# Stick-breaking attention phase: reordered PE schedule at the small units, with placed slots in `att` and per-pair loops on ACT, DVE and Pool shifted by one unit

A Trainium2 kernel in raw Bass, reviewed for correctness before it was run.

## The reference

~~~python
import jax, jax.numpy as jnp
from jax import lax
import numpy as np
D_MODEL = 1024
BATCH = 1
SEQ = 1024
DEPTH = 2
N_MIXERS = 2
N_LRU_LAYERS = (DEPTH + 1) // 2
N_SB_LAYERS = DEPTH // 2
LRU_HEADS = max(4, D_MODEL // 64)
LRU_BLOCK = max(16, (((4 * D_MODEL) // 3) // LRU_HEADS) // 16 * 16)
LRU_WIDTH = LRU_HEADS * LRU_BLOCK
LRU_C = 8.0
CONV_WIDTH = 4
SB_HEAD_DIM = 64
SB_HEADS = max(4, D_MODEL // SB_HEAD_DIM)
SB_WIDTH = SB_HEADS * SB_HEAD_DIM
Q_BLOCK = 128
RMS_EPS = 1e-6
kernel_name = "hybrid_rglru_stickbreaking_trunk"
def rms_norm(x, g):
    xf = x.astype(jnp.float32)
    y = xf * lax.rsqrt(jnp.mean(xf * xf, axis=-1, keepdims=True) + RMS_EPS)
    return (y * g.astype(jnp.float32)).astype(x.dtype)
def causal_depthwise_conv(x, w, b):
    c = x.shape[-1]
    y = lax.conv_general_dilated(
        x, w[:, None, :].astype(x.dtype), window_strides=(1,),
        padding=[(CONV_WIDTH - 1, 0)], dimension_numbers=("NWC", "WIO", "NWC"),
        feature_group_count=c)
    return y + b.astype(x.dtype)
def _linear_recurrence_combine(left, right):
    a1, b1 = left
    a2, b2 = right
    return a1 * a2, a2 * b1 + b2
def rg_lru(x, w_gates, b_gates, lam):
    bsz, s, _ = x.shape
    xh = x.reshape(bsz, s, LRU_HEADS, LRU_BLOCK)
    gl = jnp.einsum("bshi,hio->bsho", xh, w_gates.astype(x.dtype)).astype(jnp.float32) + b_gates.astype(jnp.float32)
    r = jax.nn.sigmoid(gl[..., :LRU_BLOCK]).reshape(bsz, s, LRU_WIDTH)
    i = jax.nn.sigmoid(gl[..., LRU_BLOCK:]).reshape(bsz, s, LRU_WIDTH)
    log_a = LRU_C * r * jax.nn.log_sigmoid(lam.astype(jnp.float32))
    a = jnp.exp(log_a)
    mult = jnp.sqrt(-jnp.expm1(2.0 * log_a))
    bterm = mult * (i * x.astype(jnp.float32))
    _, h = lax.associative_scan(_linear_recurrence_combine, (a, bterm), axis=1)
    return h.astype(x.dtype)
def lru_mixer(h, w_in, conv_w, conv_b, w_gates, b_gates, lam, w_out):
    u = h @ w_in.astype(h.dtype)
    xb, gate = u[..., :LRU_WIDTH], u[..., LRU_WIDTH:]
    xb = causal_depthwise_conv(xb, conv_w, conv_b)
    y = rg_lru(xb, w_gates, b_gates, lam)
    return (y * jax.nn.silu(gate)) @ w_out.astype(h.dtype)
def stick_breaking_attention(q, k, v):
    s_len = q.shape[1]
    scale = SB_HEAD_DIM ** -0.5
    outs = []
    for qb in range(s_len // Q_BLOCK):
        t0 = qb * Q_BLOCK
        n_k = t0 + Q_BLOCK
        z = jnp.einsum("bthd,bshd->bhts", q[:, t0:n_k], k[:, :n_k]).astype(jnp.float32) * scale
        t_idx = t0 + jnp.arange(Q_BLOCK)[:, None]
        s_idx = jnp.arange(n_k)[None, :]
        causal = s_idx < t_idx
        log_beta = jax.nn.log_sigmoid(z)
        log_fail = jnp.where(causal, jax.nn.log_sigmoid(-z), 0.0)
        later = lax.cumsum(log_fail, axis=3, reverse=True) - log_fail
        att = jnp.where(causal, jnp.exp(log_beta + later), 0.0)
        outs.append(jnp.einsum("bhts,bshd->bthd", att.astype(v.dtype), v[:, :n_k]))
    return jnp.concatenate(outs, axis=1)
def sb_mixer(h, w_in, w_out):
    bsz, s, _ = h.shape
    u = h @ w_in.astype(h.dtype)
    q = u[..., :SB_WIDTH].reshape(bsz, s, SB_HEADS, SB_HEAD_DIM)
    k = u[..., SB_WIDTH:2 * SB_WIDTH].reshape(bsz, s, SB_HEADS, SB_HEAD_DIM)
    v = u[..., 2 * SB_WIDTH:3 * SB_WIDTH].reshape(bsz, s, SB_HEADS, SB_HEAD_DIM)
    gate = u[..., 3 * SB_WIDTH:]
    o = stick_breaking_attention(q, k, v).reshape(bsz, s, SB_WIDTH)
    return (o * jax.nn.silu(gate)) @ w_out.astype(h.dtype)
def setup_inputs(seed: int = 0) -> dict:
    key = jax.random.key(seed)
    ks = jax.random.split(key, 12)
    f32 = jnp.float32
    x = jax.random.normal(ks[0], (BATCH, SEQ, D_MODEL), f32)
    norm_g = 1.0 + 0.02 * jax.random.normal(ks[1], (DEPTH, D_MODEL), f32)
    final_norm_g = 1.0 + 0.02 * jax.random.normal(ks[2], (D_MODEL,), f32)
    lru_w_in = jax.random.normal(ks[3], (N_LRU_LAYERS, D_MODEL, 2 * LRU_WIDTH), f32) * D_MODEL ** -0.5
    lru_conv_w = jax.random.normal(ks[4], (N_LRU_LAYERS, CONV_WIDTH, LRU_WIDTH), f32) * CONV_WIDTH ** -0.5
    lru_conv_b = 0.01 * jax.random.normal(ks[5], (N_LRU_LAYERS, LRU_WIDTH), f32)
    lru_w_gates = jax.random.normal(ks[6], (N_LRU_LAYERS, LRU_HEADS, LRU_BLOCK, 2 * LRU_BLOCK), f32) * LRU_BLOCK ** -0.5
    lru_b_gates = 0.01 * jax.random.normal(ks[7], (N_LRU_LAYERS, LRU_HEADS, 2 * LRU_BLOCK), f32)
    u = jax.random.uniform(ks[8], (N_LRU_LAYERS, LRU_WIDTH), f32, minval=0.9, maxval=0.999)
    a0 = u ** (1.0 / LRU_C)
    lru_lambda = jnp.log(a0) - jnp.log1p(-a0)
    lru_w_out = jax.random.normal(ks[9], (N_LRU_LAYERS, LRU_WIDTH, D_MODEL), f32) * LRU_WIDTH ** -0.5
    sb_w_in = jax.random.normal(ks[10], (N_SB_LAYERS, D_MODEL, 4 * SB_WIDTH), f32) * D_MODEL ** -0.5
    sb_w_out = jax.random.normal(ks[11], (N_SB_LAYERS, SB_WIDTH, D_MODEL), f32) * SB_WIDTH ** -0.5
    return {"x": x, "norm_g": norm_g, "final_norm_g": final_norm_g,
            "lru_w_in": lru_w_in, "lru_conv_w": lru_conv_w, "lru_conv_b": lru_conv_b,
            "lru_w_gates": lru_w_gates, "lru_b_gates": lru_b_gates, "lru_lambda": lru_lambda,
            "lru_w_out": lru_w_out, "sb_w_in": sb_w_in, "sb_w_out": sb_w_out}
def reference(x, norm_g, final_norm_g, lru_w_in, lru_conv_w, lru_conv_b, lru_w_gates,
              lru_b_gates, lru_lambda, lru_w_out, sb_w_in, sb_w_out):
    for layer in range(DEPTH):
        h = rms_norm(x, norm_g[layer])
        j = layer // N_MIXERS
        if layer % N_MIXERS == 0:
            y = lru_mixer(h, lru_w_in[j], lru_conv_w[j], lru_conv_b[j], lru_w_gates[j],
                          lru_b_gates[j], lru_lambda[j], lru_w_out[j])
        else:
            y = sb_mixer(h, sb_w_in[j], sb_w_out[j])
        x = x + y
    return rms_norm(x, final_norm_g)
_drawn_inputs = setup_inputs
def setup_inputs(seed=0):
    import zlib
    import numpy as np
    out = dict(_drawn_inputs(seed))
    spreads = {}
    factors = {'norm_g': 3.594, 'final_norm_g': 2.784, 'lru_b_gates': 8.0}
    for name, (base, spread) in spreads.items():
        noise = np.random.default_rng([zlib.crc32(name.encode()), seed]).standard_normal(out[name].shape)
        drawn = base * np.exp(spread * noise) if base else spread * noise
        out[name] = __import__('jax').numpy.asarray(drawn.astype(out[name].dtype))
    for name, factor in factors.items():
        out[name] = (out[name] * factor).astype(out[name].dtype)
    return out
~~~

## The kernel before

This version passed the check below.

Parts that the change does not touch are left out, as marked.

~~~python
import concourse.bass as bass
from concourse import mybir
from contextlib import ExitStack
P = 128
T = 1024
D = 1024
KD = D // P
HALF = 512
LRU = 1280
LT = LRU // P
GRP = 5
EPS = 1e-6
N_IN = 2 * LT
N_GATE = N_IN + 2 * KD
PAIRS = 8
HD = 64
N_QKV = N_GATE + PAIRS
N_OUT2 = N_QKV + 3 * PAIRS
N_ALL = N_OUT2 + KD
UNITS = 16
ROUNDS = 24
SCALE = HD ** -0.5
MASKED = -1e30
Y_POOL, Y_DVE = 5, 2
PAR_G, PAR_CW, PAR_CB, PAR_BR, PAR_BI, PAR_LAM, PAR_FG = 0, 16, 56, 66, 76, 86, 96
PAR = 104
def build(nc, xT, params, weights, w_gate, kept, out):
    F32, F32R, BF16 = mybir.dt.float32, mybir.dt.float32r, mybir.dt.bfloat16
    ALU, ACT = mybir.AluOpType, mybir.ActivationFunctionType
    ctx = ExitStack()
    with ctx:
        def sb(name, shape, dt=F32):
            return ctx.enter_context(nc.sbuf_tensor(name, shape, dt))
        def sem(name):
            return ctx.enter_context(nc.semaphore(name))
# ... lines 36 to 57 left out
        with ExitStack() as turn:
            def tb(name, shape, dt=F32):
                return turn.enter_context(nc.sbuf_tensor(name, shape, dt))
# ... lines 61 to 83 left out
        ps = [ctx.enter_context(nc.psum_tensor(f"ps{i}", [P, T], F32)) for i in range(4)]
# ... lines 85 to 114 left out
        credited = [w_used, gw_lo_ready, taps_ready, conv_done, xblo_ready, gated_done, ri_done, ri_sig, lru_done,
                    x1_done, pg_done, silu_done, alo_done, av_done, o_done, x2_done]
        class Chain:
            def __init__(self, eng, s):
# ... lines 119 to 126 left out
            def leave(self, trips):
                assert self.k == self.per, (self.k, self.per)
                self.base, self.k = self.start + trips * self.per, 0
        def at(t, n=T):
            return slice(t * n, t * n + n)
        def dram_tile(src, t):
            return src[bass.ds(t, 1)].rearrange("a p n -> p (a n)")
        def y_col(c):
            return (c * T, (KD + c) * T) if c < KD else ((8 + c) * T, (10 + c) * T)
        PLAN, r = [], 0
        for u in range(UNITS):
            h, b = divmod(u, KD)
            b = KD - 1 - b if h else b
            PLAN.append((u, h, b, r, b // 4 + 1))
            r += b // 4 + 1
        assert r == ROUNDS
        FILL = [1, 1, 2, 2, 2, 2, 2, 2, 2, 2, 2, 2, 2, 0, 0, 0]
        assert sum(FILL) == 3 * KD
        Q_AT, K_AT, V_AT = 4, 8, 12
        W_HI_AT = (Q_AT + 1, K_AT + 1, V_AT + 1)
        W_LO_AT = (Q_AT + 1, K_AT + 1, V_AT + 2), (Q_AT + 2, K_AT + 2, V_AT + 3)
        SPLIT_AT, OUT_AT = (0, 0, 1, 1, 2, 2, 3), (2, 3, 5, 7, 9, 11, 12)
        def left(u):
            return T - (PLAN[u % UNITS][2] + 1) * P
        block = ctx.enter_context(nc.Block())
        @block.sync
        def _(sp):
            def load_weights(n, width=D):
                sp.wait_ge(*w_lo_ready.after(n - 1))
                sp.dma_start(w_stage[:, 0:width], dram_tile(weights, n)[:, 0:width]).then_inc(w_loaded, 16)
            sp.dma_start(par[:, :], params).then_inc(par_loaded, 16)
            for k in range(KD):
                sp.dma_start(rows[:, at(k)], xT[k]).then_inc(x_loaded[k], 16)
                if k == 1:
                    sp.dma_start(w_stage[:, :], weights[0]).then_inc(w_loaded, 16)
            load_weights(1)
            with sp.Fori(0, 2) as g:
                for j in range(GRP):
                    J = g * GRP + j
# ... lines 166 to 191 left out
            sp.wait_ge(*olo_ready.after(PAIRS - 1))
            def last_loads(dt, q, more):
                sp.wait_ge(*x2_done.after(dt - 2))
                sp.dma_start(fin_x[:, q, :], dram_tile(kept, dt)).then_inc(x1_loaded[q], 16)
# ... lines 196 to 202 left out
            for half in range(2):
                for k in (0, 1, 3, 2):
                    sp.wait_ge(*(fin_pool.after(half) if k == 3 else fin_dve.after(3 * half + k)))
                    sp.dma_start(out[2 * k:2 * k + 2].rearrange("k p n -> p k n")[:, :, at(half, HALF)],
                                 fin_out[:, 2 * k:2 * k + 2, at(half, HALF)]).then_inc(stored, 16)
            sp.wait_ge(stored, 16 * KD)
        @block.gpsimd
        def _(pool):
# ... lines 211 to 218 left out
            nc.gpsimd.affine_select(out=ident[:, :], in_=ident[:, :], compare_op=ALU.not_equal, fill=1.0,
                                    base=0, pattern=[[-1, P]], channel_multiplier=1).then_inc(consts, 1)
            pool.wait_ge(consts, 5)
            nc.gpsimd.tensor_copy(ident_b[:, :], ident[:, :]).then_inc(consts, 1)
            link(nc.gpsimd.memset(mask[:, :], 0.0))
            nc.gpsimd.affine_select(out=mask[:, :], in_=mask[:, :], compare_op=ALU.is_ge, fill=MASKED,
                                    base=-1, pattern=[[-1, P]], channel_multiplier=1).then_inc(consts, 1)
            def low(dst, src, hi):
                return nc.gpsimd.tensor_tensor(dst, src, hi.bitcast(F32), ALU.subtract)
            def weight_lo(n, m, width=D):
                pool.wait_ge(*w_hi_ready.after(n))
                low(w_lo[:, m, 0:width], w_stage[:, 0:width], w_hi[:, m, 0:width]).then_inc(w_lo_ready.sem, 1)
            for n in range(2):
                weight_lo(n, n)
            with pool.Fori(0, 2) as g:
                for j in range(GRP):
                    J = g * GRP + j
                    weight_lo(J * 2 + 2, 0)
                    pool.wait_ge(*xbhi_ready.after(J))
                    low(xb_lo[:, at(j % 3)], conv[:, j % 3, :], xb_hi[:, at(j % 3)]).then_inc(xblo_ready.sem, 1)
                    weight_lo(J * 2 + 3, 1)
                    pool.wait_ge(*gw_hi_ready.after(J))
                    low(gw_lo[:, :], gw_stage[:, :], gw_hi[:, :]).then_inc(gw_lo_ready.sem, 1)
                    pool.wait_ge(*gsig_done.after(J))
                    nc.gpsimd.tensor_tensor(gated[:, j % 3, :], gated[:, j % 3, :], rows[:, bass.ts(J, T)],
                                            ALU.mult).then_inc(gsilu_done.sem, 1)
            pool.wait_ge(*w_used.after(N_IN - 1))
            for c in range(LT - Y_DVE):
                hi, lo = y_col(c)
                if c < Y_POOL:
                    pool.wait_ge(*lru_done.after(c))
                    nc.gpsimd.tensor_copy(split[:, hi:hi + T], rows[:, at(c)]).then_inc(yhi_pool.sem, 1)
                    pool.wait_ge(*yhi_pool.after(c))
                else:
                    pool.wait_ge(*yhi_act.after(c - Y_POOL))
                low(split[:, lo:lo + T], rows[:, at(c)], split[:, hi:hi + T]).then_inc(ylo_pool.sem, 1)
            with pool.Fori(N_IN // 2 + 1, N_GATE // 2) as i:
                for m in range(2):
# ... lines 257 to 259 left out
            def silu(p, m):
                pool.wait_ge(*bsig_done.after(p))
                nc.gpsimd.tensor_tensor(rows[:, at(p) if isinstance(p, int) else bass.ts(p, T)],
                                        rows[:, at(p) if isinstance(p, int) else bass.ts(p, T)], beta[:, m, :],
                                        ALU.mult).then_inc(silu_done.sem, 1)
            weight_lo(N_GATE + 2, 0)
            weight_lo(N_GATE + 3, 1)
            silu(0, 0)
            silu(1, 1)
            with pool.Fori(1, PAIRS // 2) as i:
                for m in range(2):
                    silu(i * 2 + m, m)
                    weight_lo(i * 2 + m + N_GATE + 2, m)
            def k_lower(p, s, h):
                pool.wait_ge(*khi_done.after(p))
                own = slice(h * HD, h * HD + HD)
                low(k_low[own, s, :], proj[own, :], k_pair[own, s, h, :]).then_inc(klo_done.sem, 1)
                pool.wait_ge(*klo_done.after(2 * p + h))
            def weight_lo_half(n, m, half):
                if half == 0:
                    pool.wait_ge(*w_hi_ready.after(n))
                ins = low(w_lo[:, m, at(half, HALF)], w_stage[:, at(half, HALF)], w_hi[:, m, at(half, HALF)])
                if half == 1:
                    ins.then_inc(w_lo_ready.sem, 1)
            def attend(p, u):
                lo = left(u)
                pool.wait_ge(*scan_done.after(p * UNITS + u))
                nc.gpsimd.tensor_tensor(beta[:, u % 2, lo:T], beta[:, u % 2, lo:T], fail[:, u % 2, lo + 1:T + 1],
                                        ALU.mult).then_inc(att_done.sem, 1)
            def pair(i, s, more):
                p = i * 2 + s
                for u in range(UNITS):
                    if u + 1 < UNITS:
                        attend(p, u + 1)
                    elif more:
                        attend(p + 1, 0)
                    if more and u in (K_AT + 3, K_AT + 4):
                        pool.wait_ge(*att_done.after(p * UNITS + u + 1))
                        k_lower(p + 1, 1 - s, u - K_AT - 3)
                    for half in range(2):
                        if more and u in W_LO_AT[half]:
                            c = 3 * s + W_LO_AT[half].index(u) + N_QKV + 5
                            weight_lo_half(i * 6 + c, c % 2, half)
            weight_lo(N_QKV + 2, 0)
            pool.wait_ge(*w_lo_ready.after(N_QKV + 2))
            k_lower(0, 0, 0)
            k_lower(0, 0, 1)
            for n in range(N_QKV + 3, N_QKV + 5):
                weight_lo(n, n % 2)
            attend(0, 0)
            with pool.Fori(0, PAIRS // 2 - 1) as i:
                for s in range(2):
                    pair(i, s, True)
            pair(PAIRS // 2 - 1, 0, True)
            pair(PAIRS // 2 - 1, 1, False)
            with pool.Fori(0, KD // 2 - 1) as i:
                for m in range(2):
                    weight_lo(i * 2 + m + N_OUT2 + 2, m)
            for half in range(2):
                cols = at(half, HALF)
                pool.wait_ge(*scale_ready.after(2 + half))
                pool.wait_ge(*half_gain.after(half))
                x = rows[:, (KD - 2) * T:KD * T].rearrange("p (k n) -> p k n", k=2)[:, :, cols]
                rms = scale[:, cols].rearrange("p (a n) -> p a n", a=1).to_broadcast([P, 2, HALF])
                nc.gpsimd.tensor_tensor(fin_out[:, KD - 2:KD, cols], x, rms, ALU.mult).then_inc(fin_pool.sem, 1)
        @block.scalar
        def _(act):
            link = Chain(act, act_step)
            def weight_hi(n, m, width=D):
                act.wait_ge(w_loaded, (n + 1) * 16)
                act.wait_ge(*w_used.after(n - 2))
                nc.scalar.copy(w_hi[:, m, 0:width], w_stage[:, 0:width]).then_inc(w_hi_ready.sem, 1)
            def square(k, t):
                total, ring = sq_buf[t]
                if k >= 3:
                    act.wait_ge(*sq_added.after((KD - 1) * t + k - 3))
                dst = total if k == 0 else ring[:, k % 2, :]
                nc.scalar.activation(dst, rows[:, at(k)], ACT.Square).then_inc(sq_ready.sem, 1)
            def h_high(k, gain):
# ... lines 339 to 342 left out
            def keep_scale(t):
                act.wait_ge(*rstd_spread.after(t))
                nc.scalar.copy(scale[:, :], ps[2][:, :]).then_inc(scale_ready.sem, 1)
            act.wait_ge(par_loaded, 16)
            link(nc.scalar.activation(tiny[:, 0, :], par[:, PAR_LAM:PAR_LAM + LT], ACT.Abs))
# ... lines 348 to 370 left out
            with act.Fori(0, 2) as g:
                link.enter(g, GRP)
                for j in range(GRP):
                    J = g * GRP + j
                    weight_hi(J * 2 + 2, 0)
                    act.wait_ge(*conv_done.after(J))
                    act.wait_ge(*ri_done.after(J - 1 if j == 0 else J - 2))
                    nc.scalar.copy(xb_hi[:, at(j % 3)], conv[:, j % 3, :]).then_inc(xbhi_ready.sem, 1)
                    weight_hi(J * 2 + 3, 1)
                    act.wait_ge(*gated_done.after(J))
                    nc.scalar.activation(rows[:, bass.ts(J, T)], gated[:, j % 3, :], ACT.Sigmoid).then_inc(gsig_done.sem, 1)
                    act.wait_ge(gw_loaded, (J + 1) * 16)
                    act.wait_ge(*ri_done.after(J - 1))
                    nc.scalar.copy(gw_hi[:, :], gw_stage[:, :]).then_inc(gw_hi_ready.sem, 1)
                    if j > 0:
                        gates(J - 1, j - 1)
# ... lines 387 to 389 left out
            for c in range(Y_POOL, LT):
                act.wait_ge(*lru_done.after(c))
                hi, lo = y_col(c)
                nc.scalar.copy(split[:, hi:hi + T], rows[:, at(c)]).then_inc(yhi_act.sem, 1)
            for i in range(KD // 2):
                n = N_IN + 4 * i + 2
# ... lines 396 to 414 left out
            def gate_sigmoid(p, m):
                act.wait_ge(*pg_done.after(p))
                act.wait_ge(*silu_done.after(p - 2))
                nc.scalar.activation(beta[:, m, :], rows[:, at(p) if isinstance(p, int) else bass.ts(p, T)], ACT.Sigmoid).then_inc(bsig_done.sem, 1)
            gate_sigmoid(0, 0)
            gate_sigmoid(1, 1)
# ... lines 421 to 424 left out
            def q_high(p, s):
                act.wait_ge(*proj_done.after(p * 3))
                for h in range(2):
                    own = slice(h * HD, h * HD + HD)
                    ins = nc.scalar.copy(q_pair[own, s, h, :], proj[own, :])
                ins.then_inc(qhi_done.sem, 1)
            def k_high(p, s):
                act.wait_ge(*proj_done.after(p * 3 + 1))
                for h in range(2):
                    own = slice(h * HD, h * HD + HD)
                    ins = nc.scalar.copy(k_pair[own, s, h, :], proj[own, :])
                ins.then_inc(khi_done.sem, 1)
            def v_high(p, s):
                act.wait_ge(*vturn_done.after(p))
                nc.scalar.copy(v_pair[:, s, :, :, 0:HD], ps[0][:, :].rearrange("p (k h d) -> p k h d", k=KD, h=2)).then_inc(vhi_done.sem, 1)
            def sigmoids(p, u, free=True):
                lo = left(u)
                U = p * UNITS + u
                act.wait_ge(*z_ready.after(U))
                if free:
                    prev = PLAN[(u - 2) % UNITS]
                    act.wait_ge(*att_done.after(U - 2))
                    act.wait_ge(*turn_done.after(p * ROUNDS + (prev[3] + prev[4] - 1 - (ROUNDS if u < 2 else 0))))
                nc.scalar.activation(fail[:, u % 2, lo:T], ps[1][:, lo:T], ACT.Sigmoid, scale=-SCALE)
                nc.scalar.activation(beta[:, u % 2, lo:T], ps[1][:, lo:T], ACT.Sigmoid, scale=SCALE).then_inc(sig_done.sem, 1)
            def o_second(p, k):
                h, bank = k // 4, k % 2
                act.wait_ge(*av_done.after(p * UNITS + 2 * k + 1))
                act.wait_ge(*o_done.after(p * KD + k - 1))
                nc.scalar.copy(o_part[h * HD:h * HD + HD, :, :],
                               ps[3][HD:P, at(bank, HALF)].rearrange("p (u x n) -> p u x n", u=2, x=2)[:, :, 0, :]).then_inc(opart_done.sem, 1)
            def o_high(p):
                act.wait_ge(*o_done.after(p * KD + KD - 1))
                nc.scalar.copy(h_hi[:, at(p)], rows[:, at(p)]).then_inc(ohi_ready.sem, 1)
            def pair(i, s, more):
                p = i * 2 + s
                for u, h, b, r, n in PLAN:
                    act.wait_ge(*av_done.after(p * UNITS + u - 1))
                    for x in range(n):
                        cnt, bank = min(4, b + 1 - 4 * x), (r + x) % 2
                        act.wait_ge(*turn_done.after(p * ROUNDS + r + x))
                        nc.scalar.copy(att[:, 4 * x:4 * x + cnt, 0, :],
                                       ps[2][:, bank * HALF:bank * HALF + cnt * P].rearrange("p (k n) -> p k n", k=cnt)).then_inc(ahi_done.sem, 1)
                    if u + 2 < UNITS:
                        sigmoids(p, u + 2)
                    elif more:
                        sigmoids(p + 1, u + 2 - UNITS)
                    if u % 2 == 0 and u > 0:
                        o_second(p, u // 2 - 1)
                    if more and u == Q_AT + 1:
                        q_high(p + 1, 1 - s)
                    if more and u == K_AT + 1:
                        k_high(p + 1, 1 - s)
                    if more and u in W_HI_AT:
                        c = 3 * s + W_HI_AT.index(u) + N_QKV + 5
                        weight_hi(i * 6 + c, c % 2)
                    if more and u == V_AT + 2:
                        v_high(p + 1, 1 - s)
                    if u == UNITS - 1:
                        o_second(p, KD - 1)
                    if not more and u == 0:
                        act.wait_ge(*w_used.after(N_OUT2 - 1))
                    for c in range(PAIRS - 1):
                        if not more and u == SPLIT_AT[c]:
                            o_high(c)
            q_high(0, 0)
            weight_hi(N_QKV + 2, 0)
            k_high(0, 0)
            weight_hi(N_QKV + 3, 1)
            weight_hi(N_QKV + 4, 0)
            v_high(0, 0)
            sigmoids(0, 0, False)
            sigmoids(0, 1, False)
            with act.Fori(0, PAIRS // 2 - 1) as i:
                for s in range(2):
                    pair(i, s, True)
            pair(PAIRS // 2 - 1, 0, True)
            pair(PAIRS // 2 - 1, 1, False)
            o_high(PAIRS - 1)
            for dt in range(KD - 1):
                if dt < KD - 2:
                    weight_hi(N_OUT2 + dt + 2, dt % 2)
                act.wait_ge(*x2_done.after(dt))
                square(dt, 2)
                nc.scalar.activation(rows[:, at(dt)], rows[:, at(dt)], ACT.Copy, scale=par[:, PAR_FG + dt:PAR_FG + dt + 1]).then_inc(gain_done.sem, 1)
            act.wait_ge(*sq_added.after(3 * KD - 6))
            for half in range(2):
                x2 = rows[:, (KD - 1) * T + half * HALF:(KD - 1) * T + half * HALF + HALF]
                act.wait_ge(*half_x2.after(half))
                nc.scalar.activation(fin_sq[:, 1, at(half, HALF)], x2, ACT.Square).then_inc(half_sq.sem, 1)
                nc.scalar.activation(x2, x2, ACT.Copy, scale=par[:, PAR_FG + KD - 1:PAR_FG + KD]).then_inc(half_gain.sem, 1)
                act.wait_ge(*sums_done.after(2 + half))
                tok = slice(half * KD // 2, (half + 1) * KD // 2)
                nc.scalar.activation(rstd[:, tok], ps[3][:, tok], ACT.Sqrt, bias=eps[:, :], scale=1.0 / D).then_inc(root_done.sem, 1)
                act.wait_ge(*rstd_spread.after(2 + half))
                nc.scalar.copy(scale[:, at(half, HALF)], ps[2][:, at(half, HALF)]).then_inc(scale_ready.sem, 1)
        @block.vector
        def _(dve):
# ... lines 523 to 536 left out
            nc.vector.tensor_scalar(kappa2, kappa, -2.0, None, ALU.mult).then_inc(decay_ready, 1)
            def low(dst, src, hi):
                return nc.vector.tensor_tensor(dst, src, hi.bitcast(F32), ALU.subtract)
            def add_square(k, t):
# ... lines 541 to 570 left out
            with dve.Fori(0, 2) as g:
                link.enter(g, GRP * 8)
                for j in range(GRP):
                    J = g * GRP + j
# ... lines 575 to 598 left out
            for c in range(LT - Y_DVE, LT):
                dve.wait_ge(*yhi_act.after(c - Y_POOL))
                hi, lo = y_col(c)
                low(split[:, lo:lo + T], rows[:, at(c)], split[:, hi:hi + T]).then_inc(ylo_dve.sem, 1)
            dve.wait_ge(*ylo_pool.after(LT - Y_DVE - 1))
            dve.wait_ge(*ylo_dve.after(Y_DVE - 1))
# ... lines 605 to 640 left out
            def v_low(p, s):
                dve.wait_ge(*vhi_done.after(p))
                low(v_pair[:, s, :, :, HD:P], ps[0][:, :].rearrange("p (k h d) -> p k h d", k=KD, h=2),
                    v_pair[:, s, :, :, 0:HD]).then_inc(vlo_done.sem, 1)
            def products(p, u):
                lo = left(u)
                dve.wait_ge(*sig_done.after(p * UNITS + u))
                keys = fail[:, u % 2, lo:T][:, ::-1]
                nc.vector.tensor_tensor_scan(keys, keys, zero[:, :].to_broadcast([P, T - lo]), 1.0, ALU.mult, ALU.add).then_inc(scan_done.sem, 1)
            def o_lower(p):
                dve.wait_ge(*ohi_ready.after(p))
                low(h_lo[:, at(p)], rows[:, at(p)], h_hi[:, at(p)]).then_inc(olo_ready.sem, 1)
            def o_join(p, k):
                h, bank = k // 4, k % 2
                own = slice(h * HD, h * HD + HD)
                v_hi = ps[3][0:HD, at(bank, HALF)].rearrange("p (u x n) -> p u x n", u=2, x=2)
                part = o_part[own, :, :]
                dve.wait_ge(*opart_done.after(p * KD + k))
                link(nc.vector.tensor_tensor(part, v_hi[:, :, 1, :], part, ALU.add))
                link(nc.vector.tensor_tensor(part, v_hi[:, :, 0, :], part, ALU.add))
                dst = rows[own, bass.ds(p * T + min(PLAN[2 * k][2], PLAN[2 * k + 1][2]) * P, 2 * P)]
                nc.vector.tensor_tensor(dst, dst, part.rearrange("p u n -> p (u n)"), ALU.mult).then_inc(o_done.sem, 1)
            def pair(i, s, more):
                p = i * 2 + s
                for u, h, b, r, n in PLAN:
                    if u + 1 < UNITS:
                        products(p, u + 1)
                    elif more:
                        products(p + 1, 0)
                    for x in range(n):
                        cnt, bank = min(4, b + 1 - 4 * x), (r + x) % 2
                        dve.wait_ge(*ahi_done.after(p * ROUNDS + r + x))
                        low(att[:, 4 * x:4 * x + cnt, 1, :],
                            ps[2][:, bank * HALF:bank * HALF + cnt * P].rearrange("p (k n) -> p k n", k=cnt),
                            att[:, 4 * x:4 * x + cnt, 0, :]).then_inc(alo_done.sem, 1)
                    if u % 2 == 0 and u > 0:
                        o_join(p, u // 2 - 1)
                    if more and u in (Q_AT, K_AT, V_AT + 1):
                        kind = (Q_AT, K_AT, V_AT + 1).index(u)
                        if kind == 1:
                            dve.wait_ge(*qlo_done.after(p + 1))
                        if kind == 2:
                            dve.wait_ge(*klo_done.after(2 * p + 3))
                        scaled(i * 6 + 3 * s + 3 + kind + N_QKV)
                    if more and u == Q_AT + 2:
                        q_low(p + 1, 1 - s)
                    if more and u == K_AT + 2:
                        k_double(p + 1, 1 - s)
                    if more and u == V_AT + 3:
                        v_low(p + 1, 1 - s)
                    if u == UNITS - 1:
                        o_join(p, KD - 1)
                    for c in range(PAIRS - 1):
                        if not more and u == SPLIT_AT[c]:
                            o_lower(c)
            scaled(N_QKV)
            q_low(0, 0)
            dve.wait_ge(*qlo_done.after(0))
            scaled(N_QKV + 1)
            k_double(0, 0)
            dve.wait_ge(*klo_done.after(1))
            scaled(N_QKV + 2)
            v_low(0, 0)
            products(0, 0)
            with dve.Fori(0, PAIRS // 2 - 1) as i:
                link.enter(i, 4 * KD)
                for s in range(2):
                    pair(i, s, True)
                link.leave(PAIRS // 2 - 1)
            pair(PAIRS // 2 - 1, 0, True)
            pair(PAIRS // 2 - 1, 1, False)
            o_lower(PAIRS - 1)
            dve.wait_ge(*olo_ready.after(PAIRS - 1))
            for dt in range(KD - 1):
                dve.wait_ge(*w_used.after(N_OUT2 + dt))
                dve.wait_ge(x1_loaded[dt % 2], 16 * (dt // 2 + 1))
                nc.vector.tensor_tensor(rows[:, at(dt)], ps[dt % 2][:, :], fin_x[:, dt % 2, :], ALU.add).then_inc(x2_done.sem, 1)
                if dt:
                    add_square(dt, 2)
            def last_x2(half):
                cols = at(half, HALF)
                dve.wait_ge(*half_used.after(half))
                dve.wait_ge(x1_loaded[1], 16 * (KD // 2))
                nc.vector.tensor_tensor(rows[:, (KD - 1) * T + half * HALF:(KD - 1) * T + half * HALF + HALF], ps[1][:, cols],
                                        fin_x[:, 1, cols], ALU.add).then_inc(half_x2.sem, 1)
            def last_invert(half):
# ... lines 727 to 729 left out
            def finish(half, pairs):
                cols = at(half, HALF)
                dve.wait_ge(*scale_ready.after(2 + half))
                dve.wait_ge(*gain_done.after(KD - 2))
# ... lines 734 to 745 left out
        def _(pe):
# ... lines 747 to 752 left out
            def spread(t, blocks=range(KD)):
# ... lines 754 to 757 left out
                ins.then_inc(rstd_spread.sem, 1)
            def tile_product(dst, wh, wl, hi, lo, first, last):
                for s in range(2):
                    cols = at(s, HALF)
# ... lines 762 to 777 left out
            def gate_products(J, j):
                pe.wait_ge(*gw_lo_ready.after(J))
                pe.wait_ge(*ri_sig.after(J - 1))
                pe.wait_ge(*xblo_ready.after(J + 1 if j < GRP - 1 else J))
                slots = [s for s in range(3) if 0 <= j - 1 + s < GRP]
                for s in slots:
# ... lines 784 to 790 left out
            for g in range(2):
                for j in range(GRP):
                    J = g * GRP + j
# ... lines 794 to 803 left out
            with pe.Fori(0, KD // 2) as i:
                for m in range(2):
                    for q in range(2):
# ... lines 807 to 810 left out
                        for c5 in range(GRP):
                            c = m * GRP + c5
                            if q == 0:
                                pe.wait_ge(*(ylo_pool.after(c) if c < LT - Y_DVE else ylo_dve.after(c - LT + Y_DVE)))
                            ins = tile_product(ps[q], w_hi[:, q, at(c5, P)], w_lo[:, q, at(c5, P)], *y_col(c), c == 0, c == LT - 1)
                        ins.then_inc(w_used.sem, 1)
# ... lines 817 to 830 left out
            def fill(i, s, u):
                p = i * 2 + s + 1
                for x in range(sum(FILL[:u]), sum(FILL[:u + 1])):
                    kind, ch = divmod(x, KD)
                    c = 3 * s + 3 + kind + N_QKV
                    if ch == 0:
                        pe.wait_ge(*w_lo_ready.after(i * 6 + c))
                        pe.wait_ge(*(vlo_done.after(p - 1) if kind == 0 else proj_done.after(p * 3 + kind - 1)))
                    ins = chunk(c % 2, ch, ps[0])
                    if ch == KD - 1:
                        ins.then_inc(w_used.sem, 1)
            def scores(p, s, u):
                h, b = PLAN[u][1:3]
                lo = T - (b + 1) * P
                own, blk = slice(h * HD, h * HD + HD), at(b, P)
                if u == 0:
                    pe.wait_ge(*qlo_done.after(p))
                    pe.wait_ge(*klo_done.after(2 * p + 1))
                    pe.wait_ge(*kdup_done.after(p))
                for a, e in ((max(lo, HALF), T), (lo, HALF)):
                    if a >= e:
                        continue
                    keys = slice(a - lo, e - lo)
                    nc.tensor.matmul(ps[1][:, a:e], q_pair[:, s, h, blk], k_pair[:, s, h, keys], start=True, stop=False)
                    ins = nc.tensor.matmul(ps[1][:, a:e], q_pair[own, s, h, blk], k_low[own, s, keys], start=False, stop=e < T)
                    if e == T:
                        ins = nc.tensor.matmul(ps[1][:, T - P:T], ident_b[:, :], mask[:, :], start=False, stop=True)
                ins.then_inc(z_ready.sem, 1)
            def turn(p, u, h, b, r, n):
                pe.wait_ge(*att_done.after(p * UNITS + u))
                lo = T - (b + 1) * P
                for x in range(n):
                    bank = (r + x) % 2
                    pe.wait_ge(*alo_done.after(p * ROUNDS + r + x - 2))
                    for y in range(4 * x, min(4 * x + 4, b + 1)):
                        ins = nc.tensor.transpose(ps[2][:, bank * HALF + (y % 4) * P:bank * HALF + (y % 4) * P + P],
                                                  beta[:, u % 2, lo + y * P:lo + y * P + P], ident[:, :])
                    ins.then_inc(turn_done.sem, 1)
            def values(p, s, u, h, b, r, n):
                bank = (u // 2) % 2
                if u % 2 == 0:
                    pe.wait_ge(*o_done.after(p * KD + u // 2 - 2))
                if u == 0:
                    pe.wait_ge(*vlo_done.after(p))
                col = bank * HALF + (b % 2) * 2 * P
                for x in range(n):
                    pe.wait_ge(*alo_done.after(p * ROUNDS + r + x))
                    for y in range(4 * x, min(4 * x + 4, b + 1)):
                        ins = nc.tensor.matmul(ps[3][:, col:col + 2 * P], v_pair[:, s, y, h, :],
                                               att[:, y, :, :].rearrange("p x n -> p (x n)"), start=y == 0, stop=y == b)
                ins.then_inc(av_done.sem, 1)
            def pair(i, s, more):
                p = i * 2 + s
                for u, h, b, r, n in PLAN:
                    turn(p, u, h, b, r, n)
                    if u + 2 < UNITS or more:
                        pe.wait_ge(*sig_done.after(p * UNITS + u + 1))
                        if u + 2 < UNITS:
                            scores(p, s, u + 2)
                        else:
                            scores(p + 1, 1 - s, u + 2 - UNITS)
                    if more:
                        fill(i, s, u)
                    if more and u == V_AT + 2:
                        turn_v(p + 1)
                    if not more and u in OUT_AT:
                        if u == OUT_AT[0]:
                            pe.wait_ge(*w_lo_ready.after(N_OUT2))
                            pe.wait_ge(*vlo_done.after(PAIRS - 1))
                        pe.wait_ge(*olo_ready.after(OUT_AT.index(u)))
                        chunk(0, OUT_AT.index(u), ps[0])
                    if not more and u == UNITS - 1:
                        pe.wait_ge(*w_lo_ready.after(N_OUT2 + 1))
                        pe.wait_ge(*sig_done.after(p * UNITS + UNITS - 1))
                        chunk(1, 0, ps[1])
                    values(p, s, u, h, b, r, n)
            pe.wait_ge(*pg_done.after(PAIRS - 2))
            project(N_QKV, 0, ps[0])
            pe.wait_ge(*proj_done.after(0))
            project(N_QKV + 1, 1, ps[0])
            pe.wait_ge(*proj_done.after(1))
            project(N_QKV + 2, 0, ps[0])
            pe.wait_ge(*pg_done.after(PAIRS - 1))
            scores(0, 0, 0)
            turn_v(0)
            pe.wait_ge(*sig_done.after(0))
            scores(0, 0, 1)
            with pe.Fori(0, PAIRS // 2 - 1) as i:
                for s in range(2):
                    pair(i, s, True)
            pair(PAIRS // 2 - 1, 0, True)
            pair(PAIRS // 2 - 1, 1, False)
            for c in range(1, KD - 1):
                chunk(1, c, ps[1])
            pe.wait_ge(*olo_ready.after(PAIRS - 1))
            for m in range(2):
                chunk(m, KD - 1, ps[m]).then_inc(w_used.sem, 1)
            with pe.Fori(1, KD // 2 - 1) as i:
                for q in range(2):
                    pe.wait_ge(*x2_done.after(i * 2 + q - 2))
# ... lines 931 to 933 left out
            def half_sums(half):
                pe.wait_ge(*sq_added.after(3 * KD - 5))
                pe.wait_ge(*half_sq.after(half))
                for k in range(half * KD // 2, (half + 1) * KD // 2):
                    nc.tensor.matmul(ps[3][:, k:k + 1], fin_sum[:, at(k, P)], ones[:, :], start=True, stop=False)
                    ins = nc.tensor.matmul(ps[3][:, k:k + 1], fin_sq[:, 1, at(k, P)], ones[:, :], start=False, stop=True)
                ins.then_inc(sums_done.sem, 1)
            pe.wait_ge(*x2_done.after(KD - 3))
            pe.wait_ge(*w_lo_ready.after(N_ALL - 1))
            for half in range(2):
                cols = at(half, HALF)
                for c in range(KD):
                    if half == 1 and c == 3:
                        half_sums(0)
                    if half == 1 and c == 6:
# ... lines 949 to 957 left out
def kernel(**inputs):
# ... lines 959 to 994 left out
    for name, v in host.items():
        v = np.ascontiguousarray(v)
        arrays[f"in_{name}"] = v
        args.append(nc.dram_tensor(f"in_{name}", v.shape, mybir.dt.from_np(v.dtype), kind="ExternalInput").ap())
    out = nc.dram_tensor("out_dram", (KD, P, T), mybir.dt.float32, kind="ExternalOutput").ap()
    kept = nc.dram_tensor("kept_x1", (KD, P, T), mybir.dt.float32, kind="Internal").ap()
# ... lines 1001 to 1004 left out
~~~

## The change

For short units the PE used to wait while ACT and DVE split the transposed weights into high and low parts. The change issues the transpose of unit u+1 and the scores of unit u+3 before the value product of unit u wherever both units fit in `att` side by side; `PLACE` gives each unit its slots and `EARLY` lists the units treated this way. ACT, DVE and Pool now run steps 1 to 16 per pair. Step 16 prepares unit 0 of the next pair, and a short prologue handles unit 0 of pair 0.

~~~diff
--- before.py
+++ after.py
@@ -139,14 +139,19 @@
             b = KD - 1 - b if h else b
             PLAN.append((u, h, b, r, b // 4 + 1))
             r += b // 4 + 1
         assert r == ROUNDS
+        PLACE = [3, 4, 0, 4, 0, 0, 0, 0, 0, 0, 0, 0, 0, 4, 0, 2]
+        EARLY = (13, 14, 15, 0, 1, 2, 3)
+        for u in EARLY:
+            mine, last = (set(range(PLACE[x], PLACE[x] + PLAN[x][2] + 1)) for x in (u, (u - 1) % UNITS))
+            assert not mine & last and max(mine) < KD
         FILL = [1, 1, 2, 2, 2, 2, 2, 2, 2, 2, 2, 2, 2, 0, 0, 0]
         assert sum(FILL) == 3 * KD
         Q_AT, K_AT, V_AT = 4, 8, 12
         W_HI_AT = (Q_AT + 1, K_AT + 1, V_AT + 1)
         W_LO_AT = (Q_AT + 1, K_AT + 1, V_AT + 2), (Q_AT + 2, K_AT + 2, V_AT + 3)
-        SPLIT_AT, OUT_AT = (0, 0, 1, 1, 2, 2, 3), (2, 3, 5, 7, 9, 11, 12)
+        SPLIT_AT, OUT_AT = (1, 1, 2, 2, 3, 3, 4), (2, 3, 5, 7, 9, 11, 12)
         def left(u):
             return T - (PLAN[u % UNITS][2] + 1) * P
         block = ctx.enter_context(nc.Block())
         @block.sync
@@ -287,27 +292,28 @@
                 nc.gpsimd.tensor_tensor(beta[:, u % 2, lo:T], beta[:, u % 2, lo:T], fail[:, u % 2, lo + 1:T + 1],
                                         ALU.mult).then_inc(att_done.sem, 1)
             def pair(i, s, more):
                 p = i * 2 + s
-                for u in range(UNITS):
-                    if u + 1 < UNITS:
-                        attend(p, u + 1)
+                for e in range(1, UNITS + 1):
+                    if e + 1 < UNITS:
+                        attend(p, e + 1)
                     elif more:
-                        attend(p + 1, 0)
-                    if more and u in (K_AT + 3, K_AT + 4):
-                        pool.wait_ge(*att_done.after(p * UNITS + u + 1))
-                        k_lower(p + 1, 1 - s, u - K_AT - 3)
+                        attend(p + 1, e + 1 - UNITS)
+                    if more and e in (K_AT + 3, K_AT + 4):
+                        pool.wait_ge(*att_done.after(p * UNITS + e + 1))
+                        k_lower(p + 1, 1 - s, e - K_AT - 3)
                     for half in range(2):
-                        if more and u in W_LO_AT[half]:
-                            c = 3 * s + W_LO_AT[half].index(u) + N_QKV + 5
+                        if more and e in W_LO_AT[half]:
+                            c = 3 * s + W_LO_AT[half].index(e) + N_QKV + 5
                             weight_lo_half(i * 6 + c, c % 2, half)
             weight_lo(N_QKV + 2, 0)
             pool.wait_ge(*w_lo_ready.after(N_QKV + 2))
             k_lower(0, 0, 0)
             k_lower(0, 0, 1)
             for n in range(N_QKV + 3, N_QKV + 5):
                 weight_lo(n, n % 2)
             attend(0, 0)
+            attend(0, 1)
             with pool.Fori(0, PAIRS // 2 - 1) as i:
                 for s in range(2):
                     pair(i, s, True)
             pair(PAIRS // 2 - 1, 0, True)
@@ -455,38 +461,42 @@
                                ps[3][HD:P, at(bank, HALF)].rearrange("p (u x n) -> p u x n", u=2, x=2)[:, :, 0, :]).then_inc(opart_done.sem, 1)
             def o_high(p):
                 act.wait_ge(*o_done.after(p * KD + KD - 1))
                 nc.scalar.copy(h_hi[:, at(p)], rows[:, at(p)]).then_inc(ohi_ready.sem, 1)
+            def att_high(p, e, first=False):
+                h, b, r, n = PLAN[e % UNITS][1:]
+                if not first:
+                    act.wait_ge(*av_done.after(p * UNITS + e - (2 if e % UNITS in EARLY else 1)))
+                r += e // UNITS * ROUNDS
+                for x in range(n):
+                    cnt, bank, place = min(4, b + 1 - 4 * x), (r + x) % 2, PLACE[e % UNITS] + 4 * x
+                    act.wait_ge(*turn_done.after(p * ROUNDS + r + x))
+                    nc.scalar.copy(att[:, place:place + cnt, 0, :],
+                                   ps[2][:, bank * HALF:bank * HALF + cnt * P].rearrange("p (k n) -> p k n", k=cnt)).then_inc(ahi_done.sem, 1)
             def pair(i, s, more):
                 p = i * 2 + s
-                for u, h, b, r, n in PLAN:
-                    act.wait_ge(*av_done.after(p * UNITS + u - 1))
-                    for x in range(n):
-                        cnt, bank = min(4, b + 1 - 4 * x), (r + x) % 2
-                        act.wait_ge(*turn_done.after(p * ROUNDS + r + x))
-                        nc.scalar.copy(att[:, 4 * x:4 * x + cnt, 0, :],
-                                       ps[2][:, bank * HALF:bank * HALF + cnt * P].rearrange("p (k n) -> p k n", k=cnt)).then_inc(ahi_done.sem, 1)
-                    if u + 2 < UNITS:
-                        sigmoids(p, u + 2)
+                for e in range(1, UNITS + 1):
+                    if e < UNITS or more:
+                        att_high(p, e)
+                    if e + 2 < UNITS:
+                        sigmoids(p, e + 2)
                     elif more:
-                        sigmoids(p + 1, u + 2 - UNITS)
-                    if u % 2 == 0 and u > 0:
-                        o_second(p, u // 2 - 1)
-                    if more and u == Q_AT + 1:
+                        sigmoids(p + 1, e + 2 - UNITS)
+                    if e % 2 == 0:
+                        o_second(p, e // 2 - 1)
+                    if more and e == Q_AT + 1:
                         q_high(p + 1, 1 - s)
-                    if more and u == K_AT + 1:
+                    if more and e == K_AT + 1:
                         k_high(p + 1, 1 - s)
-                    if more and u in W_HI_AT:
-                        c = 3 * s + W_HI_AT.index(u) + N_QKV + 5
+                    if more and e in W_HI_AT:
+                        c = 3 * s + W_HI_AT.index(e) + N_QKV + 5
                         weight_hi(i * 6 + c, c % 2)
-                    if more and u == V_AT + 2:
+                    if more and e == V_AT + 2:
                         v_high(p + 1, 1 - s)
-                    if u == UNITS - 1:
-                        o_second(p, KD - 1)
-                    if not more and u == 0:
+                    if not more and e == 1:
                         act.wait_ge(*w_used.after(N_OUT2 - 1))
                     for c in range(PAIRS - 1):
-                        if not more and u == SPLIT_AT[c]:
+                        if not more and e == SPLIT_AT[c]:
                             o_high(c)
             q_high(0, 0)
             weight_hi(N_QKV + 2, 0)
             k_high(0, 0)
@@ -494,8 +504,10 @@
             weight_hi(N_QKV + 4, 0)
             v_high(0, 0)
             sigmoids(0, 0, False)
             sigmoids(0, 1, False)
+            att_high(0, 0, True)
+            sigmoids(0, 2)
             with act.Fori(0, PAIRS // 2 - 1) as i:
                 for s in range(2):
                     pair(i, s, True)
             pair(PAIRS // 2 - 1, 0, True)
@@ -659,40 +671,43 @@
                 link(nc.vector.tensor_tensor(part, v_hi[:, :, 1, :], part, ALU.add))
                 link(nc.vector.tensor_tensor(part, v_hi[:, :, 0, :], part, ALU.add))
                 dst = rows[own, bass.ds(p * T + min(PLAN[2 * k][2], PLAN[2 * k + 1][2]) * P, 2 * P)]
                 nc.vector.tensor_tensor(dst, dst, part.rearrange("p u n -> p (u n)"), ALU.mult).then_inc(o_done.sem, 1)
+            def att_low(p, e):
+                h, b, r, n = PLAN[e % UNITS][1:]
+                r += e // UNITS * ROUNDS
+                for x in range(n):
+                    cnt, bank, place = min(4, b + 1 - 4 * x), (r + x) % 2, PLACE[e % UNITS] + 4 * x
+                    dve.wait_ge(*ahi_done.after(p * ROUNDS + r + x))
+                    low(att[:, place:place + cnt, 1, :],
+                        ps[2][:, bank * HALF:bank * HALF + cnt * P].rearrange("p (k n) -> p k n", k=cnt),
+                        att[:, place:place + cnt, 0, :]).then_inc(alo_done.sem, 1)
             def pair(i, s, more):
                 p = i * 2 + s
-                for u, h, b, r, n in PLAN:
-                    if u + 1 < UNITS:
-                        products(p, u + 1)
+                for e in range(1, UNITS + 1):
+                    if e + 1 < UNITS:
+                        products(p, e + 1)
                     elif more:
-                        products(p + 1, 0)
-                    for x in range(n):
-                        cnt, bank = min(4, b + 1 - 4 * x), (r + x) % 2
-                        dve.wait_ge(*ahi_done.after(p * ROUNDS + r + x))
-                        low(att[:, 4 * x:4 * x + cnt, 1, :],
-                            ps[2][:, bank * HALF:bank * HALF + cnt * P].rearrange("p (k n) -> p k n", k=cnt),
-                            att[:, 4 * x:4 * x + cnt, 0, :]).then_inc(alo_done.sem, 1)
-                    if u % 2 == 0 and u > 0:
-                        o_join(p, u // 2 - 1)
-                    if more and u in (Q_AT, K_AT, V_AT + 1):
-                        kind = (Q_AT, K_AT, V_AT + 1).index(u)
+                        products(p + 1, e + 1 - UNITS)
+                    if e < UNITS or more:
+                        att_low(p, e)
+                    if e % 2 == 0:
+                        o_join(p, e // 2 - 1)
+                    if more and e in (Q_AT, K_AT, V_AT + 1):
+                        kind = (Q_AT, K_AT, V_AT + 1).index(e)
                         if kind == 1:
                             dve.wait_ge(*qlo_done.after(p + 1))
                         if kind == 2:
                             dve.wait_ge(*klo_done.after(2 * p + 3))
                         scaled(i * 6 + 3 * s + 3 + kind + N_QKV)
-                    if more and u == Q_AT + 2:
+                    if more and e == Q_AT + 2:
                         q_low(p + 1, 1 - s)
-                    if more and u == K_AT + 2:
+                    if more and e == K_AT + 2:
                         k_double(p + 1, 1 - s)
-                    if more and u == V_AT + 3:
+                    if more and e == V_AT + 3:
                         v_low(p + 1, 1 - s)
-                    if u == UNITS - 1:
-                        o_join(p, KD - 1)
                     for c in range(PAIRS - 1):
-                        if not more and u == SPLIT_AT[c]:
+                        if not more and e == SPLIT_AT[c]:
                             o_lower(c)
             scaled(N_QKV)
             q_low(0, 0)
             dve.wait_ge(*qlo_done.after(0))
@@ -701,8 +716,10 @@
             dve.wait_ge(*klo_done.after(1))
             scaled(N_QKV + 2)
             v_low(0, 0)
             products(0, 0)
+            products(0, 1)
+            att_low(0, 0)
             with dve.Fori(0, PAIRS // 2 - 1) as i:
                 link.enter(i, 4 * KD)
                 for s in range(2):
                     pair(i, s, True)
@@ -855,19 +872,21 @@
                     ins = nc.tensor.matmul(ps[1][:, a:e], q_pair[own, s, h, blk], k_low[own, s, keys], start=False, stop=e < T)
                     if e == T:
                         ins = nc.tensor.matmul(ps[1][:, T - P:T], ident_b[:, :], mask[:, :], start=False, stop=True)
                 ins.then_inc(z_ready.sem, 1)
-            def turn(p, u, h, b, r, n):
+            def turn(p, u):
+                h, b, r, n = PLAN[u][1:]
                 pe.wait_ge(*att_done.after(p * UNITS + u))
-                lo = T - (b + 1) * P
+                lo = left(u)
                 for x in range(n):
                     bank = (r + x) % 2
                     pe.wait_ge(*alo_done.after(p * ROUNDS + r + x - 2))
                     for y in range(4 * x, min(4 * x + 4, b + 1)):
                         ins = nc.tensor.transpose(ps[2][:, bank * HALF + (y % 4) * P:bank * HALF + (y % 4) * P + P],
                                                   beta[:, u % 2, lo + y * P:lo + y * P + P], ident[:, :])
                     ins.then_inc(turn_done.sem, 1)
-            def values(p, s, u, h, b, r, n):
+            def values(p, s, u):
+                h, b, r, n = PLAN[u][1:]
                 bank = (u // 2) % 2
                 if u % 2 == 0:
                     pe.wait_ge(*o_done.after(p * KD + u // 2 - 2))
                 if u == 0:
@@ -876,20 +895,27 @@
                 for x in range(n):
                     pe.wait_ge(*alo_done.after(p * ROUNDS + r + x))
                     for y in range(4 * x, min(4 * x + 4, b + 1)):
                         ins = nc.tensor.matmul(ps[3][:, col:col + 2 * P], v_pair[:, s, y, h, :],
-                                               att[:, y, :, :].rearrange("p x n -> p (x n)"), start=y == 0, stop=y == b)
+                                               att[:, PLACE[u] + y, :, :].rearrange("p x n -> p (x n)"), start=y == 0, stop=y == b)
                 ins.then_inc(av_done.sem, 1)
+            def prepare(p, s, e, more):
+                if e < UNITS:
+                    turn(p, e)
+                elif more:
+                    turn(p + 1, 0)
+                if e + 2 < UNITS or more:
+                    pe.wait_ge(*sig_done.after(p * UNITS + e + 1))
+                    if e + 2 < UNITS:
+                        scores(p, s, e + 2)
+                    else:
+                        scores(p + 1, 1 - s, e + 2 - UNITS)
             def pair(i, s, more):
                 p = i * 2 + s
-                for u, h, b, r, n in PLAN:
-                    turn(p, u, h, b, r, n)
-                    if u + 2 < UNITS or more:
-                        pe.wait_ge(*sig_done.after(p * UNITS + u + 1))
-                        if u + 2 < UNITS:
-                            scores(p, s, u + 2)
-                        else:
-                            scores(p + 1, 1 - s, u + 2 - UNITS)
+                for u in range(UNITS):
+                    early = (u + 1) % UNITS in EARLY
+                    if early:
+                        prepare(p, s, u + 1, more)
                     if more:
                         fill(i, s, u)
                     if more and u == V_AT + 2:
                         turn_v(p + 1)
@@ -902,9 +928,11 @@
                     if not more and u == UNITS - 1:
                         pe.wait_ge(*w_lo_ready.after(N_OUT2 + 1))
                         pe.wait_ge(*sig_done.after(p * UNITS + UNITS - 1))
                         chunk(1, 0, ps[1])
-                    values(p, s, u, h, b, r, n)
+                    values(p, s, u)
+                    if not early:
+                        prepare(p, s, u + 1, more)
             pe.wait_ge(*pg_done.after(PAIRS - 2))
             project(N_QKV, 0, ps[0])
             pe.wait_ge(*proj_done.after(0))
             project(N_QKV + 1, 1, ps[0])
@@ -914,8 +942,9 @@
             scores(0, 0, 0)
             turn_v(0)
             pe.wait_ge(*sig_done.after(0))
             scores(0, 0, 1)
+            prepare(0, 0, 0, True)
             with pe.Fori(0, PAIRS // 2 - 1) as i:
                 for s in range(2):
                     pair(i, s, True)
             pair(PAIRS // 2 - 1, 0, True)
~~~

## The check

The check is the build for the chip, then a run in the instruction-level simulator with its race detector on. The run must end, and the outputs must be finite and agree with the reference within bounds. The ways it can end:

A. it passes
B. a data race: two accesses to the same memory (SBUF, PSUM or DRAM) that nothing orders, a PSUM bank conflict among them
C. a semaphore race: a wait that different increments can meet, or an increment or clear that is not ordered with a wait and can change what the wait sees
D. deadlock or hang: instructions wait on each other for ever, whether the build finds the cycle, the simulator stops, or the run times out
E. NaN or inf turns up in an output or on the way
F. wrong values: finite, but they differ from the reference by more than the check allows
G. a read of memory that was never written or still holds another tile's data, or an access out of bounds
H. the build refuses the kernel: no space, an operand or instruction that the hardware rules do not allow, or a check of the builder such as low-precision accumulation
I. the chip stops the program with an error

## The review, before the run

**Slots of `att` (least trusted place).** ACT writes the high half, DVE the low half, and PE reads both in `values`. For an early unit ACT waits only for `av_done` of unit e-2, so unit e-1 may still be in use.
- With b = 0..7 then 7..0, the slots are u12 {0-3}, u13 {4-6}, u14 {0,1}, u15 {2}, u0 {3}, u1 {4,5}, u2 {0-2}, u3 {4-7}. Every neighbouring pair is disjoint, and the build asserts it.
- Units 4 to 12 use `PLACE` 0 and wait for e-1. Unit 4 {0-4} overlaps unit 3, but it is not early.
- Step 16 takes `e % UNITS` = 0 and waits for `p*16+14`, leaving only unit 15 {2} in flight against {3}.
- The DVE low writes follow `ahi_done`, so they inherit the ACT wait. `values` reads `PLACE[u] + y`, matching both writers.

**Rounds and banks of `ps[2]`.** `r += e // UNITS * ROUNDS` adds 24, which is even, so bank parity agrees with PE's `turn(p + 1, 0)`. `turn` still waits for `alo_done` of round r-2, so PE writes one bank while ACT and DVE read the other. For one round DVE follows ACT through `ahi_done`.

**`ps[1]`, `beta`, `fail`.**
- `prepare` keeps the wait for `sig_done` of e+1 before scores e+2. At e = 14, 15, 16 this gives counts 15, 16, 17 ahead of units 0, 1, 2 of the next pair.
- `sigmoids` runs 0, 1, 2 in the prologue, then 3..15, 0', 1', 2' per pair, each once. It still waits for `att_done` and `turn_done` two units back.

**`ps[3]`.** `o_second` and `o_join` run at e = 2, 4, .. 16 for k = 0..7. `values(2k+4)` waits for `o_done` of k, so the bank is free. The last join of a pair now follows `att_low` of the next unit 0. That needs `turn(p+1,0)` and, through ACT's wait, `values(14)`, both of which PE issues before `values(15)`, so there is no cycle.

**Deadlock at the pair seam.** PE now asks for `scores(p+1,0)` at u = 13, before `values(13)`.
- It needs `klo_done`, from Pool at e = 12, behind `attend(13)`, DVE `products(13)` and ACT `sigmoids(13)` at e = 11.
- It needs `kdup_done`. Its producer is not shown, but `k_double` sits at DVE e = 10. It needs `sig_done(15)` from ACT e = 13, fed by `prepare(13)` at PE u = 12. None of the visible sources waits for `values(13)`.
- At u = 14 PE waits for `sig_done(16)`. ACT issues that before `v_high`, so `v_high` waiting for `turn_v` closes no loop.
- DVE's V `scaled` at e = 13 needs the fill that ends at PE u = 12 and Pool's e = 12; both come earlier.
- ACT's third `weight_hi` at e = 13 waits for the same fill, after `sigmoids(15)` has gone out.

**Counts.** Pool attends units 0 and 1 in the prologue, then 2..15, 0', 1'. DVE `products` follows the same order. `link` gets 2 per join, 16 per pair, 32 per trip, equal to `4 * KD`. The lowest `av_done` index in the loop is -1, as before; `first=True` avoids -2.

**Last pair.** Steps 14 to 16 issue no foreign scores or sigmoids, and step 16 still joins k = 7. `SPLIT_AT` is now (1,1,2,2,3,3,4). Chunk 0 at PE u = 2 needs `o_lower(0)` at DVE e = 1, and chunk 6 at u = 12 needs e = 4. The `w_used` wait at e = 1 still precedes the first `o_high`.

**Projection buffers.** Fill, `proj` and `ps[0]` keep their waits. `fill(0)` needs `vlo_done` from DVE e = 15 of the previous pair, which is ahead of it.

**Numerics and memory.** The arithmetic and key order are unchanged, there is no new allocation, and every slot read was written in the same unit.

The remaining doubt lies in omitted lines: the credit sizes, and where the memory of `att` was used earlier.

A 0.89, B 0.04, C 0.01, D 0.03, E 0.003, F 0.015, G 0.005, H 0.005, I 0.002.

Forecast: A

## The result

The version passed the check.

## Which parts matter

Each of these was run through the same check:

- the change without its part at lines 291 to 310 (from `for u in range(UNITS):`) of the kernel before: passed the check

## Why

The version passed, so these lines explain why it holds. No run shown breaks any of them, and each slip below is not run.

**Slots of `att`.** For an early unit the PE issues the transposes of e before the value product of e-1. ACT can then write the weights of e while those of e-1 are still being read. ACT's guard is `(2 if e % UNITS in EARLY else 1)`, so only the slots separate the two units.

With `PLACE` they are u12 {0-3}, u13 {4-6}, u14 {0,1}, u15 {2}, u0 {3}, u1 {4,5}, u2 {0-2}, u3 {4-7}. Neighbours are disjoint, and `assert not mine & last and max(mine) < KD` checks this at build. DVE writes after `ahi_done`, and `values` reads `PLACE[u] + y`, the place both writers use.

With zeros in `PLACE`, u1 would write {0,1} over u0's {0}, and the assert would refuse it. Unit 4 cannot join `EARLY`: its 5 slots and unit 3's 4 make 9, against 8. For units outside `EARLY` the PE issues `values(e-1)` before `turn(e)`, and ACT keeps the e-1 wait.

**Banks of `ps[2]`.** The PE runs one unit ahead, but `turn` still waits for `alo_done` of round r-2. Unit 13 has r = 21 and needs round 19, the last round of unit 11, which does not depend on `values(12)`. At the seam ACT and DVE add `e // UNITS * ROUNDS`, which is 24 and even. Their bank parity therefore matches the PE's `turn(p + 1, 0)`. Leaving the term out would make them wait for unit 0's old round, already done, and could let them read the bank before the new transposes land.

**Seam between pairs.** At PE trip u = 14, `prepare` waits for `sig_done` of index 16. ACT issues those sigmoids at e = 14, and their scores came from the PE at u = 13. In ACT's code order they stand before `v_high`, which needs `turn_v`, and the PE issues `turn_v` after that `prepare`. No cycle closes. At u = 15 the wait is for index 17, issued by ACT at e = 15 from scores issued by the PE at u = 14.

**Counts.** ACT's prologue issues sigmoids 0, 1, 2. Each pair then issues 3 to 15 and, except the last, units 0, 1, 2 of the next. DVE products run 0, 1, then in each pair 2 to 15 and, except in the last, 0, 1 of the next. Joins run at e = 2, 4, ..., 16, eight per pair. With two links each and two pairs per trip they give 32, which is `4 * KD`.

`SPLIT_AT` had to move because the loop no longer has a step 0. With the old `(0, 0, 1, 1, ...)`, `o_high` and `o_lower` would skip c = 0 and 1. `ohi_ready` and `olo_ready` would then fall two short of what their waits count, and the kernel would hang: `o_lower(5)` at DVE e = 2 would already wait for a sixth `o_high` that ACT cannot reach.

**Pool.** The run without the Pool part also passed, and the code explains it. The old loop issues `attend(p, u + 1)` at step u. The new one issues `attend(p, e + 1)` at step e, with `attend(0, 1)` moved to the prologue. Order and placement of `k_lower` and `weight_lo_half` are identical; only the loop boundary moves. The Pool part is therefore an alignment of the text and is not needed for correctness.

**Not settled.** Only the Pool part was removed on its own. The ACT, DVE and PE parts were not tried separately. The declaration of `att`, the producer of `kdup_done` and the handling of `credited` are in lines left out, and no timing is shown.

## On a chip

The simulator pass covers one set of values, and no chip run is shown. The Trainium skill's PSUM page says that two engines on one bank and quadrant at once raise an error on silicon. The semaphores on `ps[2]` and `ps[3]` keep the engines apart in the code, but their timing on a chip was not observed.

## The review in hindsight

The forecast was right. The step that decided it was listing the slots of the seven early units and of unit 12 and finding "Every neighbouring pair is disjoint", together with ACT's wait for unit e-2. The trace of the seam, with `sig_done(15)` placed at ACT e = 13 and `sig_done(16)` placed before `v_high`, found no cycle in the visible code; index 17 was counted there but not traced.

One thing could have been said more sharply. The review notes that Pool "attends units 0 and 1 in the prologue, then 2..15, 0', 1'", but does not set that beside the old stream. Doing so shows the same instruction order as before, with only the loop boundary moved. The run without the Pool part agrees. This is a missed simplification and not an error in the argument.

The doubt it left on omitted lines was fair, and the pass gives no sign of trouble there.

## What to carry to other kernels

When a consumer is moved behind the next producer step, check that the two steps use disjoint slots, and check the wait that replaced the old guard against them with real slot numbers. When a loop is shifted by one step, write out each engine's instruction order before and after. A shift can amount to no more than a moved loop boundary, as on Pool here, or it can change the order, as it does for the last join of a pair on ACT and DVE. Also check every table indexed by the old step, such as `SPLIT_AT`, against the new range.
